# A change to a kernel

A Trainium2 kernel in raw Bass. Each change is traced through the code before it is run; then its result is given, and at the end why.

## The inputs

From the reference program:

~~~python
D_MODEL = 1024
BATCH = 1
SEQ = 256
DEPTH = 2
CHUNK = 64
DN_HEADS = 8
DN_DK = 128
DN_DV = 128
DN_WIDTH = DN_HEADS * DN_DK
CONV_K = 4
SA_HEADS = 8
SA_HD = 128
SA_WIDTH = SA_HEADS * SA_HD
IDX_HEADS = 8
IDX_HD = 64
TOPK_MAX = 256
Q_BLOCK = 128
XA_HEADS = 4
XA_HD = 256
XA_WIDTH = XA_HEADS * XA_HD
N_MEM = 256
ROPE_THETA = 500000.0
ROPE_DIV = 4
D_FF = ((8 * D_MODEL // 3 + 255) // 256) * 256
N_BRANCH = 3
NORM_EPS = 1e-6
IN_SIZES = (DN_WIDTH, DN_WIDTH, DN_HEADS * DN_DV, DN_HEADS * DN_DV, DN_HEADS, DN_HEADS,
            SA_WIDTH, SA_WIDTH, SA_WIDTH, IDX_HEADS * IDX_HD, IDX_HD, IDX_HEADS,
            XA_WIDTH, N_BRANCH * D_MODEL)
N_IN = sum(IN_SIZES)
GRID_W = 64
CTX_LEN = 256
N_EVEN = (DEPTH + 1) // 2
N_ODD = DEPTH // 2
N_MOD = 6
EPS = 1e-6
ROPE_BASE = 10000.0
POOL_WINDOWS = (2, 4, 8, 16)
POOL_GROUP = D_MODEL // 16
POOL_WIDTH = POOL_GROUP * len(POOL_WINDOWS)
DIFF_HEAD_DIM = 64
DIFF_V_DIM = 2 * DIFF_HEAD_DIM
MLA_HEADS = D_MODEL // 128
def setup_inputs(seed=0):
    out = dict(first_inputs(seed))
    for name, value in second_inputs(seed + 1).items():
        if name != "x":
            out[name + "_2"] = value
    return out
def setup_inputs(seed=0):
    import zlib
    import numpy as np
    out = dict(_drawn_inputs(seed))
    spreads = {}
    factors = {'norm_mem': 5.749,
     'dn_norm': 3.416,
     'mod_b_2': 2.856,
     'pool_scale_2': 2.674,
     'q_norm_g_2': 5.73,
     'kv_norm_g_2': 4.273}
    for name, (base, spread) in spreads.items():
        noise = np.random.default_rng([zlib.crc32(name.encode()), seed]).standard_normal(out[name].shape)
        drawn = base * np.exp(spread * noise) if base else spread * noise
        out[name] = __import__('jax').numpy.asarray(drawn.astype(out[name].dtype))
    for name, factor in factors.items():
        out[name] = (out[name] * factor).astype(out[name].dtype)
    return out
~~~

## The kernel

This version passes the check below. Parts that the changes do not touch are left out, as marked.

~~~python
import math
from contextlib import ExitStack
import numpy as np
import concourse.bass as bass
from concourse import mybir
F32 = mybir.dt.float32
I32 = mybir.dt.int32
F32R = mybir.dt.float32r
ACT = mybir.ActivationFunctionType
ALU = mybir.AluOpType
AXX = mybir.AxisListType.X
P = 128
D = 1024
KT = D // P
T = 256
# ... lines 16 to 105 left out
    at, off = {}, 0
    for name, a in parts.items():
        at[name] = (off, a.shape[1])
# ... lines 109 to 119 left out
    count = np.zeros((P, 2, T), np.float32)
# ... lines 121 to 140 left out
    def sem(self, stage):
        if stage not in self.sems:
            self.sems[stage] = self.ctx.enter_context(self.nc.semaphore(stage))
            self.counted[stage] = 0
        return self.sems[stage]
# ... lines 146 to 151 left out
    def at(self, stage, tag):
        return self.sem(stage), self.value(stage, tag)
# ... lines 154 to 166 left out
    def count(self, stage=None, tag=None, by=1):
        stage = stage or f"{self.name}_step"
        n = self.c.advance(stage, by)
        if tag is not None:
            self.c.found[(stage, tag)] = n
        self.latest = (stage, n)
        return self.c.sem(stage), by
# ... lines 174 to 195 left out
class Stream:
    def __init__(self):
        self.phases, self.total = {}, 0
        self.split, self.split_total = {}, 0
    def add(self, name, source, n, width=SLAB, first=0, split=False):
        self.phases[name] = (source, self.total, n, width, first)
        self.total += n
        if split:
            self.split[name] = self.split_total
# ... lines 205 to 212 left out
        at = sync.value_load(slab_of[0:1, r:r + 1], min_val=0, max_val=EXPERT_SLABS * (NE - 1))
# ... lines 214 to 243 left out
def gemm_tensor(te, stream, name, ring, tag, rhs, cols, tiles=KT):
# ... lines 245 to 303 left out
def norm_vector(ve, tag, src, gain, root, out, tiles, cols, streams=None):
# ... lines 305 to 309 left out
    for at, g, _ in parts:
# ... lines 311 to 316 left out
        for at, _, shift in parts:
# ... lines 318 to 387 left out
def att_vector(ve, tag, units, P_of, mx, sm, scale, combine=None):
# ... lines 389 to 407 left out
        at = 0
# ... lines 409 to 423 left out
    def back(u):
# ... lines 425 to 437 left out
        else:
# ... lines 439 to 442 left out
            ins = nc.vector.scalar_tensor_tensor(out=s[:, 0, 0:nk], in0=s[:, 0, 0:nk], scalar=r[:, 0:1],
                                                 in1=s[:, 1, 0:nk], op0=ALU.mult, op1=ALU.subtract)
# ... lines 445 to 493 left out
def rounded_tensor(te, stream, name, rounded):
    _, g0, _, _, _ = stream.phases[name]
    s0 = stream.split[name]
    nc, c = te.c.nc, te.c
    high, low = rounded
    def products(q, turn, pairs):
# ... lines 500 to 506 left out
        last.then_inc(c.sem("split_used"), 1)
    return products
def round_high(sc, stream, name, ring, high):
    _, g0, _, _, _ = stream.phases[name]
    s0 = stream.split[name]
    nc, c = sc.c.nc, sc.c
    def step(q, turn):
        g, s = g0 + q, s0 + q
        sc.eng.wait_ge(c.sem(f"slab_loaded{g % RING}"), (turn + (g // RING + 1)) * 16)
        if s >= 3:
            sc.eng.wait_ge(c.sem("split_used"), turn * RING + (s - 2))
        nc.scalar.activation(high[:, s % 3, :], ring[:, g % RING, :], ACT.Copy).then_inc(c.sem("high_ready"), 1)
    return step
def round_low(eng, stream, name, ring, rounded, subtract):
    _, g0, _, _, _ = stream.phases[name]
    s0 = stream.split[name]
    c = eng.c
    high, low = rounded
    def step(q, turn):
        g, s = g0 + q, s0 + q
        eng.eng.wait_ge(c.sem("high_ready"), turn * RING + (s + 1))
        subtract(low[:, s % 3, :], ring[:, g % RING, :], high[:, s % 3, :], ALU.subtract)\
            .then_inc(c.sem(f"slab_done{g % RING}"), 1)
    return step
def split_vector(ve, tag, src, high, low):
    nc = ve.c.nc
    ve.eng.wait_ge(*ve.last())
    nc.vector.tensor_copy(high, src).then_inc(*ve.count())
    ve.eng.wait_ge(*ve.last())
    nc.vector.tensor_tensor(low, src, high, ALU.subtract).then_inc(*ve.count("split", tag))
def split_gemm_tensor(te, stream, name, tag, rounded, x, cols=T, part=None):
# ... lines 538 to 540 left out
    products = rounded_tensor(te, stream, name, rounded)
# ... lines 542 to 560 left out
def split_gemm_read(rd, stream, name, tag, read, copy_slab=None, part=None):
    _, g0, n, _, _ = stream.phases[name]
    first, end = part or (0, n)
    s0 = stream.split[name]
# ... lines 565 to 570 left out
    if turns:
        with rd.eng.Fori(0, turns) as turn:
            for u in range(RING):
                rd.eng.wait_ge(c.sem("split_used"), turn * RING + (s0 + u + 1))
# ... lines 575 to 578 left out
    for i in range(max(first, turns * RING), end):
        rd.eng.wait_ge(c.sem("split_used"), s0 + i + 1)
# ... lines 581 to 583 left out
def split_gemm_rest(eng, stream, name, ring, rounded, subtract):
    _, _, n, _, _ = stream.phases[name]
    rest_of_slab = round_low(eng, stream, name, ring, rounded, subtract)
# ... lines 587 to 593 left out
def ffn_tensor(te, stream, name, tag, rounded, x, hidden, steps):
    c = te.c
    products = rounded_tensor(te, stream, name, rounded)
# ... lines 597 to 620 left out
def ffn_scalar(sc, stream, name, tag, ring, high, silu, steps):
    nc, c = sc.c.nc, sc.c
    u0 = stream.split[name]
# ... lines 624 to 627 left out
    def silu_of(f, turn):
        sc.eng.wait_ge(c.sem("split_used"), turn * RING + (u0 + max(3 * f + 1, 2)))
# ... lines 630 to 648 left out
def ffn_vector(ve, stream, name, tag, ring, rounded, silu, exact, hidden, tick, steps, weight=None):
# ... lines 650 to 659 left out
    rest_of_slab = round_low(ve, stream, name, ring, rounded, nc.vector.tensor_tensor)
    def hidden_of(f, turn, expert):
# ... lines 662 to 674 left out
        nc.vector.tensor_tensor(hl, h, hh, ALU.subtract).then_inc(c.sem("hidden_ready"), 1)
# ... lines 676 to 699 left out
    ve.latest = ("hidden_ready", h0 + steps)
# ... lines 701 to 715 left out
def experts_tensor(te, stream, rounded, picked, acted, hid, rows_out, spots, ident):
    _, g0, _, _, _ = stream.phases["moe"]
    s0 = stream.split["moe"]
    nc, c = te.c.nc, te.c
    mm = nc.tensor.matmul
    high, low = rounded
# ... lines 722 to 726 left out
    def gate_up(r, n, turn):
        for s in range(4):
# ... lines 729 to 738 left out
            last.then_inc(c.sem("split_used"), 1)
    def turned(r, n, turn):
        te.eng.wait_ge(c.sem("moe_hidden"), turn * 2 + (MOE_CHUNKS * r + n + 1))
        for _, j, at, rows in tiles_of(r):
# ... lines 743 to 746 left out
    def down(r, n, turn):
# ... lines 748 to 750 left out
        for f in range(2):
# ... lines 752 to 760 left out
            last.then_inc(c.sem("split_used"), 1)
# ... lines 762 to 782 left out
def experts_scalar(sc, stream, ring, high, acted, hid, rows_out, row_w):
    _, g0, _, _, _ = stream.phases["moe"]
    s0 = stream.split["moe"]
    nc, c = sc.c.nc, sc.c
    def copy_slab(q, turn):
        sc.eng.wait_ge(c.sem(f"slab_loaded{(g0 + q) % RING}"), (turn * 2 + ((g0 + q) // RING + 1)) * 16)
        sc.eng.wait_ge(c.sem("split_used"), turn * 12 + (s0 + q - 2))
        nc.scalar.activation(high[:, (s0 + q) % 3, :], ring[:, (g0 + q) % RING, :], ACT.Copy).then_inc(c.sem("high_ready"), 1)
    def silu_of(r, n, turn):
        sc.eng.wait_ge(c.sem("split_used"), turn * 12 + (s0 + expert_slab(r, n, 3, False) + 1))
        if MOE_CHUNKS * r + n >= 2:
            sc.eng.wait_ge(c.sem("moe_turned"), turn * 2 + (MOE_CHUNKS * r + n - 1))
        for _, j, at, rows in tiles_of(r):
# ... lines 796 to 800 left out
        for _, j, at, rows in tiles_of(r):
# ... lines 802 to 804 left out
    def rows_high(r):
        sc.eng.wait_ge(c.sem("split_used"), s0 + (r + 1) * EXPERT_SLABS)
        if r:
            sc.eng.wait_ge(c.sem("moe_scattered"), 4 * r)
        for n, j, at, rows in tiles_of(r):
# ... lines 810 to 832 left out
def experts_vector(ve, stream, ring, rounded, acted, hid, rows_out, row_w, add):
    _, g0, _, _, _ = stream.phases["moe"]
    s0 = stream.split["moe"]
    nc, c = ve.c.nc, ve.c
    high, low = rounded
    tt = nc.vector.tensor_tensor
    def rest_of_slab(q, turn):
        ve.eng.wait_ge(c.sem("high_ready"), turn * 12 + (s0 + q + 1))
        tt(low[:, (s0 + q) % 3, :], ring[:, (g0 + q) % RING, :], high[:, (s0 + q) % 3, :], ALU.subtract)\
# ... lines 842 to 844 left out
        for _, j, at, rows in tiles_of(r):
# ... lines 846 to 848 left out
    def hidden_low(r, n, turn):
        ve.eng.wait_ge(c.sem("moe_high"), turn * 2 + (MOE_CHUNKS * r + n + 1))
        for _, j, at, rows in tiles_of(r):
            ps = c.banks[4 + 2 * ((r + n) % 2) + j][:, 0:T].rearrange("p (f n) -> p f n", f=2)
            hh, hl = (a[:, (r + n) % 2, j, :, 0:rows] for a in hid)
            last = tt(hl, ps[:, :, 0:rows], hh, ALU.subtract)
        last.then_inc(c.sem("moe_split"), 1)
    def rows_low(r):
        ve.eng.wait_ge(c.sem("moe_rows_high"), r + 1)
        for n, j, at, rows in tiles_of(r):
            for half in range(2):
                cols = slice(512 * half, 512 * (half + 1))
                last = nc.vector.scalar_tensor_tensor(out=rows_out[1][0:rows, j, cols], in0=c.banks[2 * j + half][0:rows, :],
                                                      scalar=row_w[0:rows, n:n + 1], in1=rows_out[0][0:rows, j, cols],
                                                      op0=ALU.mult, op1=ALU.subtract)
# ... lines 864 to 899 left out
def program(nc, dram, known):
    ctx = ExitStack()
    c = Counts(nc, ctx, known)
    with ctx:
# ... lines 904 to 911 left out
        hn = sb("hn", [P, KT, T])
        squares_at = -(-nc.sbuf_base // 32) * 32
        squares = sb("squares", [P, KT * T])
        root = sb("root", [P, 512])
        rope = sb("rope", [P, 4, T])
        small = sb("small", [P, 640])
        tick = sb("tick", [P, 8])
        eps = sb("eps", [P, 4])
        mods = sb("mods", [P, DEPTH, 48, 2])
        cond = sb("cond", [P, KT, 2])
        arena_at = nc.sbuf_base
        arena = sb("arena", [P, 33 * T + 28 * T + 8 * 2048 + 1536])
        A = arena[:, 0:33 * T].rearrange("p (k t) -> p k t", t=T)
        Bq = arena[:, 33 * T:61 * T].rearrange("p (k t) -> p k t", t=T)
        W = arena[:, 61 * T:]
        k = {n: consts[:, o:o + w] for n, (o, w) in CAT.items()}
        v = {n: vecs[:, o:o + w] for n, (o, w) in VAT.items()}
        def area(i, n=2048, off=0):
            return W[:, i * 2048 + off:i * 2048 + off + n]
        sq8 = squares[:, :].rearrange("p (k t) -> p k t", t=T)
        KB, KD, VB, M, X, Pl, Y, AT = [area(i).rearrange("p (a b) -> p a b", b=P) for i in range(8)]
        MK = squares[:, :].rearrange("p (a b) -> p a b", b=P)
        DEC, DECT, EGB = [area(8, 512, 512 * i) for i in range(3)]
        WT, UU = M, Pl
        states = [area(n, 1024).rearrange("p (h v) -> p h v", v=P) for n in (6, 0)]
        VN = area(6, 1024, 1024).rearrange("p (h v) -> p h v", v=P)
        conv = [area(6).rearrange("p (k t) -> p k t", t=T), area(4).rearrange("p (k t) -> p k t", t=T), sq8]
        stok = small[:, 0:256].rearrange("p (a f) -> p a f", f=P)
        sm = lambda o, n: small[:, 256 + o:256 + o + n]
        beta, gneg, y0, y1, y2, gate = sm(0, 16), sm(16, 8), sm(24, 16), sm(40, 16), sm(56, 16), sm(72, 16)
        graw, gexp, bexp, iw = sm(88, 64), sm(152, 64), sm(216, 16), sm(232, 16)
        mx = sm(248, 6).rearrange("p (a b) -> p a b", b=2)
        smx = sm(254, 6).rearrange("p (a b) -> p a b", b=2)
        m8 = sm(264, 8)
        nrm = sm(272, 48)
        C = W[:, 0:24 * T].rearrange("p (k t) -> p k t", t=T)
        att_p = W[:, 6144:6144 + 3 * 1024].rearrange("p (r s k) -> p r s k", r=3, s=2)
        att_t = W[:, 9216:9216 + 3 * 512].rearrange("p (r k) -> p r k", r=3)
        vtok = W[:, 10752:12800].rearrange("p (a n) -> p a n", a=2)
        merged = W[:, 12800:14848].rearrange("p (k t) -> p k t", t=T)
        memn = merged
        ixk = W[:, 0:256]
        score = [A[:, 32, 0:P], W[:, 256:512]]
        relu = W[:, 512:1536].rearrange("p (r s k) -> p r s k", r=2, s=2)
        work = W[:, 1536:1792]
        negm = [A[:, 32, P:T], W[:, 1792:2048]]
        ropet = W[:, 16896:17920].rearrange("p (r s k) -> p r s k", r=2, s=2)
        def rounded(name, at, *shape):
            return nc.alloc_sbuf_tensor_at(name, [P, *shape], F32R, offset=arena_at + 4 * at)
        ffn_w = (rounded("ffn_w_high", 12288, 3, SLAB), rounded("ffn_w_low", 15360, 3, SLAB))
        w_at = 61 * T
        first_w = (rounded("first_w_high", w_at + 4096, 3, SLAB), rounded("first_w_low", w_at + 14336, 3, SLAB))
# ... lines 964 to 970 stand in the diff
        even_w = (rounded("even_w_high", 22528, 3, SLAB), rounded("even_w_low", 25600, 3, SLAB))
        even_x = (rounded("even_x_high", 8192, KT, 2 * T), rounded("even_x_low", 4096, KT, 2 * T))
        merged_x = (rounded("merged_high", w_at + 14848, KT, T), rounded("merged_low", w_at + 12800, KT, T))
        branch_tmp = W[:, 12288:12800].rearrange("p (a t) -> p a t", a=2)
        gates_w = (rounded("gates_w_high", w_at + 2048, 3, SLAB), rounded("gates_w_low", w_at + 5120, 3, SLAB))
        hidden = (rounded("hidden_high", 18432, 2, T), rounded("hidden_low", 18944, 2, T))
        ffn_x = [(rounded(f"ffn_x_high{s}", at, KT, T), rounded(f"ffn_x_low{s}", at + 2048, KT, T))
                 for s, at in enumerate((19456, 24576))]
        silu = arena[:, 23552:24064].rearrange("p (a t) -> p a t", a=2)
        exact = arena[:, 24064:24576].rearrange("p (a t) -> p a t", a=2)
        mtmp = W[:, 0:512].rearrange("p (a t) -> p a t", a=2)
        P_of = lambda u: att_p[:, u % 3]
        PT_of = lambda u: att_t[:, u % 3]
        T2 = 2 * T
        def room(at, tiles, cols):
            return arena[:, at:at + tiles * cols].rearrange("p (k t) -> p k t", t=cols)
        H, hn2, sq2 = room(0, KT, T2), room(4096, KT, T2), room(8192, KT, T2)
        Z = room(12288, 20, T2)
        att_p2 = arena[:, 22528:25600].rearrange("p (r s k) -> p r s k", r=3, s=2)
        att_t2 = arena[:, 25600:27136].rearrange("p (r k) -> p r k", r=3)
        vtok2 = arena[:, 27136:30208].rearrange("p (a n) -> p a n", a=4)
        pools = [arena[:, 30208 + 1088 * i:30208 + 1088 * (i + 1)].rearrange("p (s e t) -> p s e t", s=2, e=2) for i in range(3)]
        Zo, cqn, ckvn = room(12288, 7, T2), room(15872, 4, T), room(16896, 2, T2)
        QN, KV = room(17920, 12, T), room(20992, 16, T2)
        att_p3 = arena[:, 4096:7168].rearrange("p (r s k) -> p r s k", r=3, s=2)
        att_t3 = arena[:, 29184:30720].rearrange("p (r k) -> p r k", r=3)
        vtok3 = arena[:, 8192:12288].rearrange("p (a n) -> p a n", a=4)
        def placed(name, at, *shape):
            return nc.alloc_sbuf_tensor_at(name, [P, *shape], F32R, offset=at)
        n_rows = ROWS_AT[NE]
        xtok = (placed("xtok_high", x_at, 2, D), placed("xtok_low", squares_at, 2, D))
        rows_out = (placed("rows_high", x_at, 2, D), placed("rows_low", squares_at, 2, D))
        hid = (placed("hid_high", hn_at, 2, 2, 2, P), placed("hid_low", hn_at + 4096, 2, 2, 2, P))
        picked = (rounded("picked_high", 4096, KT, n_rows), rounded("picked_low", 4096 + KT * n_rows, KT, n_rows))
        moe_at = 4096 + 2 * KT * n_rows
        moe_w = (rounded("moe_w_high", moe_at, 3, SLAB), rounded("moe_w_low", moe_at + 3072, 3, SLAB))
        spots = rounded("spots", moe_at + 6144, len(TILES), T)
        dispatch = rounded("dispatch", moe_at + 6144, 2, n_rows)
        act_at = moe_at + 6144 + len(TILES) * T
        acted = arena[:, act_at:act_at + 1024].rearrange("p (a j n) -> p a j n", a=2, j=2)
        scr = arena[:, act_at:act_at + 1024]
        grid = scr[:, 0:128].rearrange("p (a e j) -> p a e j", a=2, e=NE)
        grid_eq = scr[:, 128:256].rearrange("p (a e j) -> p a e j", a=2, e=NE)
        spread5 = scr[:, 256:576].rearrange("p (v r e) -> p v r e", v=5, r=NE)
        keys8 = scr[:, 576:640].rearrange("p (e j) -> p e j", e=NE)
        hot = scr[:, 640:704].rearrange("p (r e) -> p r e", r=NE)
        kept = arena[:, act_at + 1024:act_at + 1024 + 256]
        five, ranked = kept[:, 0:40].rearrange("p (v e) -> p v e", v=5), kept[:, 40:80].rearrange("p (v r) -> p v r", v=5)
        chosen, key, rank_of = kept[:, 80:96], kept[:, 96:104], kept[:, 104:112]
        row_w = kept[:, 112:112 + len(TILES)]
        slab_of = kept[:, 128:136].bitcast(I32)
        w_pair = rounded("w_pair", act_at + 1024 + 256, 2, NE, 2)
# ... lines 1023 to 1060 left out
        stream = Stream()
        for l in range(DEPTH):
            stream.add(f"dn{l}", dram["w_in"][l], 33, split=True)
            stream.add(f"sa{l}", dram["w_in"][l], 28, first=33, split=True)
            stream.add(f"mod{l}0", dram["mod_w"][l], MODS - 18)
            stream.add(f"mem{l}", dram["w_mem"][l], 16, split=True)
            stream.add(f"mod{l}1", dram["mod_w"][l], 11, first=MODS - 18)
            stream.add(f"xq{l}", dram["w_in"][l], 8, first=61, split=True)
            stream.add(f"mod{l}2", dram["mod_w"][l], 7, first=MODS - 7)
            stream.add(f"gates{l}", dram["w_in"][l], 24, first=69, split=True)
            stream.add(f"branch{l}", dram["w_branch"][l], 24, split=True)
            stream.add(f"out{l}", dram["w_out"][l], 8, split=True)
            stream.add(f"ffn{l}", dram["w_ffn"][l], 3 * FT, split=True)
        stream.add("even_in", dram["even_in"], 20, split=True)
        stream.add("even_out", dram["even_out"], 8)
        for s in range(2):
            stream.add(f"even_ffn{s}", dram["even_ffn"], 3 * FT, split=True)
        stream.add("odd_in", dram["odd_in"], 7)
        stream.add("uq", dram["w_uq"], 12, width=512)
        stream.add("ukv", dram["w_ukv"], 16, width=256)
        stream.add("odd_out", dram["odd_out"], 8)
        stream.add("moe", dram["moe"], EXPERT_SLABS * NE, split=True)
        def sa_units(l):
            units = []
            for p in range(NP2):
                for h in range(0, SAH, 2):
                    nk = P * (p + 1)
                    units.append(dict(
                        logits=[[((i * 256), nk, [(Bq[:, h + i, p * P:(p + 1) * P], Bq[:, SAH + h + i, 0:nk])])
                                 for i in range(2)]],
                        nk=nk, subs=2, mask=negm[p][:, 0:nk], turn=[(i, kt) for i in range(2) for kt in range(p + 1)],
                        out=lambda pt, h=h, p=p: [
                            (i * P, [(vtok[:, kt, (h + i) * P:(h + i + 1) * P],
                                      pt[:, (i * (p + 1) + kt) * P:(i * (p + 1) + kt + 1) * P])
                                     for kt in range(p + 1)]) for i in range(2)],
                        dst=(Bq[:, 2 * SAH + h:2 * SAH + h + 2, p * P:(p + 1) * P], 256)))
            return units
        def xa_units(l):
            units = []
            for p in range(NP2):
                for h in range(0, XAH, 2):
                    units.append(dict(
                        logits=[[(i * 256, T, [(C[:, 2 * (h + i) + d, p * P:(p + 1) * P], C[:, 8 + 2 * (h + i) + d, :])
                                               for d in range(2)]) for i in range(2)]],
                        nk=T, subs=2, mask=None, turn=[(i, kt) for i in range(2) for kt in range(2)],
                        out=lambda pt, h=h: [
                            ((2 * i + d) * P, [(vtok[:, kt, (2 * (h + i) + d) * P:(2 * (h + i) + d + 1) * P],
                                                pt[:, (2 * i + kt) * P:(2 * i + kt + 1) * P]) for kt in range(2)])
                            for i in range(2) for d in range(2)],
                        dst=(C[:, 2 * h:2 * h + 4, p * P:(p + 1) * P], 512)))
            return units
        block = ctx.enter_context(nc.Block())
        @block.sync
        def _(sync):
            sy = Engine(c, sync, "sync")
            sync.dma_start(consts[:, :], dram["consts"]).then_inc(*sy.count("const_loaded", "all", 16))
            sync.dma_start(vecs[:, :], dram["vecs"]).then_inc(*sy.count("vec_loaded", "all", 16))
            sync.dma_start(x[:, :, :], dram["x"]).then_inc(*sy.count("x_loaded", "all", 16))
            load_stream(sync, stream, ring, c)
            load_experts(sync, stream, ring, c, slab_of)
        @block.gpsimd
        def _(pool):
            po = Engine(c, pool, "pool")
            pool.dma_start(root[:, 0:T].bitcast(I32), dram["pos"][0, :].partition_broadcast(P)).then_inc(*po.count("pos_loaded", "all", 16))
            for l in range(DEPTH):
                split_gemm_rest(po, stream, f"sa{l}", ring, first_w, nc.gpsimd.tensor_tensor)
                pool.wait_ge(*c.full(("o", l, NCH - 1)))
# ... lines 1128 to 1133 stand in the diff
                    else:
                        pool.wait_ge(*c.empty((("xa", l), "mixed", 3)))
                    nc.gpsimd.tensor_copy(branch_x[b][0][:, :, :], src).then_inc(*po.count("branch_high", (l, b)))
                    pool.wait_ge(*c.at("branch_high", (l, b)))
                    nc.gpsimd.tensor_tensor(branch_x[b][1][:, :, :], src, branch_x[b][0][:, :, :], ALU.subtract)\
                        .then_inc(*po.count("branch_split", (l, b)))
            pool.wait_ge(*c.at("x_new", (DEPTH - 1, "out")))
            for dst, name in ((H[:, :, T:T2], "ctx"), (rope[:, :, :].rearrange("p a t -> p (a t)"), "tables2"),
                              (rot_ax, "rot_ax"), (pool_w, "pool_w")):
                pool.dma_start(dst, dram[name]).then_inc(*po.count("second_loaded", "all", 16))
            for a in pools:
                nc.gpsimd.memset(a.rearrange("p s e t -> p (s e t)"), 0.0).then_inc(*po.count("pools_cleared", "all"))
            pool.wait_ge(*c.at("result", "x"))
            pool.dma_start(dram["y"], x[:, :, :]).then_inc(*po.count("stored", "y", 16))
            pool.wait_ge(*c.at("stored", "y"))
        @block.tensor
        def _(pe):
            te = Tensor(c, pe)
            pe.wait_ge(*c.at("const_loaded", "all"))
            ident, mm = k["ident"], nc.tensor.matmul
            te.in_turn = BANKS - 1
            pe.wait_ge(*c.at("cond_silu", "all"))
            pe.wait_ge(*te.take("mods", bank=BANKS - 1))
            mod_bank, mod_next = te.bank, [0] * DEPTH
            def some_mods(l, count):
                for i in range(mod_next[l], mod_next[l] + count):
                    part = (i >= MODS - 18) + (i >= MODS - 7)
                    _, g0, _, _, first = stream.phases[f"mod{l}{part}"]
                    g = g0 + i - first
                    pe.wait_ge(c.sem(f"slab_loaded{g % RING}"), 16 * (g // RING + 1))
                    at = 2 * (MODS * l + i)
                    for j in range(KT):
                        last = mm(mod_bank[:, at:at + 2], ring[:, g % RING, j * P:(j + 1) * P], cond[:, j, :],
                                  start=j == 0, stop=j == KT - 1)
                    last.then_inc(c.sem(f"slab_done{g % RING}"), 1)
                mod_next[l] += count
            for l in range(DEPTH):
                norm_tensor(te, k, ("mix", l), sq8, KT, T)
                pe.wait_ge(*c.at("split", ("mix", l)))
                split_gemm_tensor(te, stream, f"dn{l}", l, first_w, first_x)
                sa_slabs = lambda *part: split_gemm_tensor(te, stream, f"sa{l}", l, first_w, first_x, part=part)
                sa_slabs(0, SA_PARTS[0])
                pe.wait_ge(*c.empty((f"dn{l}", l, 32)))
                pe.wait_ge(*te.take(("narrow", l)))
                ps = te.bank
                for p in range(NP2):
                    last = nc.tensor.transpose(ps[:, p * P:(p + 1) * P], A[:, 32, p * P:(p + 1) * P], ident)
                last.then_inc(*te.filled(("narrow", l)))
                for g in range(2):
                    sa_slabs(SA_PARTS[g] + 2 * g, SA_PARTS[g + 1])
                    pe.wait_ge(*c.at("squared", ("l2", l, g)))
# ... lines 1185 to 1295 left out
                        pe.wait_ge(*te.take(("ws", l, ch, j)))
                        ps = te.bank
                        for i in range(4):
                            h = 4 * j + i
                            last = mm(ps[rows, i * P:(i + 1) * P], WT[:, 8 * p + h, rows], S[:, h, :], start=True, stop=True)
                        last.then_inc(*te.filled(("ws", l, ch, j)))
                    if ch == 0:
                        pe.wait_ge(*c.at("qdec", (l, 3)))
                    pe.wait_ge(*te.take(("o", l, ch)))
                    o_bank = te.bank
                    for h in range(DNH):
                        mm(o_bank[:, h * 64:(h + 1) * 64], S[:, h, :], A[:, h, ch * 64:(ch + 1) * 64], start=h == 0, stop=False, skip_group_check=True)
                    for j in ROPE_AT[ch]:
                        rope_product(j)
                    some_mods(l, MODS_AT[5])
                    pe.wait_ge(*c.at("vnew", (l, ch)))
                    if ch < NCH - 1:
                        for j in range(2):
                            pe.wait_ge(*te.take(("su", l, ch, j)))
                            ps = te.bank
                            for i in range(4):
                                h = 4 * j + i
                                last = mm(ps[:, i * P:(i + 1) * P], KD[rows, 8 * p + h, :], VN[rows, h, :], start=True, stop=True)
                            last.then_inc(*te.filled(("su", l, ch, j)))
                    for h in range(DNH):
                        last = mm(o_bank[:, h * 64:(h + 1) * 64], VN[rows, h, :], AT[rows, 8 * p + h, rows], start=False, stop=h == DNH - 1, skip_group_check=True)
                    last.then_inc(*te.filled(("o", l, ch)))
                pe.wait_ge(*c.at("squared", ("o2", l)))
                token_sums(te, k, ("o2", l), sq8, DNH, NP2)
                for j in range(4):
                    kt, h0 = j // 2, 4 * (j % 2)
                    pe.wait_ge(*c.empty((f"sa{l}", l, 16 + h0 + 3)))
                    pe.wait_ge(*te.take(("svt", l, j)))
                    ps = te.bank
                    for i in range(4):
                        last = nc.tensor.transpose(ps[:, i * P:(i + 1) * P], Bq[:, 16 + h0 + i, kt * P:(kt + 1) * P], ident)
                    last.then_inc(*te.filled(("svt", l, j)))
                token_spread(te, k, ("o2", l), nrm, DNH, NP2, 2)
                some_mods(l, MODS_AT[6])
                pe.wait_ge(*c.at("index_rope", l))
                for p in range(NP2):
                    for j in range(4):
                        pe.wait_ge(*te.take(("score", l, p, j)))
                        ps = te.bank
                        r = slice(64 * (j % 2), 64 * (j % 2) + 64)
                        for i in range(2):
                            last = mm(ps[:, i * T:i * T + P * (p + 1)], Bq[r, 24 + 2 * (j // 2) + i, p * P:(p + 1) * P], ixk[r, 0:P * (p + 1)], start=True, stop=True)
                        last.then_inc(*te.filled(("score", l, p, j)))
                some_mods(l, MODS - 18 - mod_next[l])
                norm_tensor(te, k, ("mem", l), sq8, KT, T)
                pe.wait_ge(*c.at("split", ("mem", l)))
                split_gemm_tensor(te, stream, f"mem{l}", l, mem_w, mem_x)
                pe.wait_ge(*c.at("roped", (l, 9)))
                pe.wait_ge(*c.empty(("svt", l, 3)))
                att_tensor(te, k, ("sa", l), sa_units(l), P_of, PT_of, ident, lambda: some_mods(l, 1))
                pe.wait_ge(*c.at("split", ("late", l)))
                split_gemm_tensor(te, stream, f"xq{l}", l, mem_w, late_x)
                for j in range(4):
                    kt, h0 = j // 2, 4 * (j % 2)
                    pe.wait_ge(*c.empty((f"mem{l}", l, 8 + h0 + 3)))
                    pe.wait_ge(*te.take(("mvt", l, j)))
                    ps = te.bank
                    for i in range(4):
                        last = nc.tensor.transpose(ps[:, i * P:(i + 1) * P], C[:, 16 + h0 + i, kt * P:(kt + 1) * P], ident)
                    last.then_inc(*te.filled(("mvt", l, j)))
                pe.wait_ge(*c.empty((f"xq{l}", l, 7)))
                pe.wait_ge(*c.empty(("mvt", l, 3)))
                att_tensor(te, k, ("xa", l), xa_units(l), P_of, PT_of, ident, lambda: some_mods(l, 1))
                split_gemm_tensor(te, stream, f"gates{l}", l, gates_w, late_x)
                _, g0, _, _, _ = stream.phases[f"branch{l}"]
                products = rounded_tensor(te, stream, f"branch{l}", gates_w)
                for b in range(3):
                    pe.wait_ge(*c.at("branch_split", (l, b)))
                for i in range(24):
                    xh, xl = branch_x[i % 3]
                    pe.wait_ge(*te.take(("branch", l, i), bank=(g0 + i) % RING))
                    products(i, 0, [(te.bank[:, 0:T], kk, xh[:, kk, :], xl[:, kk, :], kk == 0, kk == KT - 1) for kk in range(KT)])
                pe.wait_ge(*c.at("merged_split", (l, KT - 1)))
                split_gemm_tensor(te, stream, f"out{l}", l, gates_w, merged_x)
                norm_tensor(te, k, ("ffn", l), sq8, KT, T)
                pe.wait_ge(*c.at("split", ("ffn", l)))
                ffn_tensor(te, stream, f"ffn{l}", l, ffn_w, ffn_x[0], hidden, FT)
            norm_tensor(te, k, "final", sq8, KT, T)
            te.in_turn = BANKS
            pe.wait_ge(*c.at("lam_prod", "all"))
            pe.wait_ge(*te.take("lam"))
            ps = te.bank
            mm(ps[:, 0:2], k["ones"], lamb[:, 0:2], start=True, stop=True).then_inc(*te.filled("lam"))
            norm_tensor(te, k, "e1", sq2, KT, T2)
            pe.wait_ge(*c.at("split", "e1"))
            split_gemm_tensor(te, stream, "even_in", 0, even_w, even_x, T2)
            pe.wait_ge(*c.at("second_loaded", "all"))
            for j in range(6):
                pe.wait_ge(*c.empty(("even_in", 0, 2 + 2 * j + 1)))
                pe.wait_ge(*te.take(("axial", j)))
                ps = te.bank
                mm(ps[:, :].rearrange("p (a t) -> p a t", a=2), rot_ax, Z[:, 2 + 2 * j:4 + 2 * j, 0:T], start=True, stop=True).then_inc(*te.filled(("axial", j)))
            for kt in range(4):
                for j in range(2):
                    pe.wait_ge(*c.empty(("even_in", 0, 19)))
                    pe.wait_ge(*te.take(("evt", kt, j)))
                    ps = te.bank
                    for i in range(3):
                        last = nc.tensor.transpose(ps[:, i * P:(i + 1) * P], Z[:, 14 + 3 * j + i, kt * P:(kt + 1) * P], ident)
                    last.then_inc(*te.filled(("evt", kt, j)))
            pe.wait_ge(*c.at("pooled", "all"))
            for j in range(2):
                pe.wait_ge(*te.take(("pool", j)))
                ps = te.bank
                mm(ps[:, :], pool_w[:, j * P:(j + 1) * P], Z[:, j, :], start=True, stop=True).then_inc(*te.filled(("pool", j)))
# ... lines 1406 to 1414 left out
            for n in range(2):
                pe.wait_ge(*c.at("split", ("e2", n)))
# ... lines 1417 to 1451 left out
            for p in range(NP2):
                for i in range(KT):
                    last = mm(ps[:, 8 * p:8 * p + 8], hn[:, i, p * P:(p + 1) * P], v["router"][:, 8 * i:8 * i + 8], start=i == 0, stop=i == KT - 1)
            last.then_inc(*te.filled("router"))
            for p in range(NP2):
                for j in range(2):
                    pe.wait_ge(*te.take(("xtok", p, j)))
                    ps = te.bank
                    for i in range(4):
                        last = nc.tensor.transpose(ps[:, i * P:(i + 1) * P], hn[:, 4 * j + i, p * P:(p + 1) * P], ident)
# ... lines 1462 to 1501 left out
        def _(act):
# ... lines 1503 to 1513 left out
            for l in range(DEPTH):
# ... lines 1515 to 1598 left out
                norm_scalar(sc, ("mem", l), memn[:, :, :], sq8, root, KT, T)
                split_gemm_read(sc, stream, f"mem{l}", l, lambda i, ps: af(tile_of(C, 8 + i), ps[:, 0:T], ACT.Copy),
                                round_high(sc, stream, f"mem{l}", ring, mem_w[0]))
# ... lines 1602 to 1679 left out
        def _(dve):
            ve = Engine(c, dve, "vector")
            def summed(name):
                return c.sem("split_used"), stream.split[name] + stream.phases[name][2]
# ... lines 1684 to 1710 left out
            for l in range(DEPTH):
                if l:
                    dve.wait_ge(*ve.last())
                norm_vector(ve, ("mix", l), x, v["norm_mix"][:, 8 * l:8 * l + 8], root, hn, KT, T)
                split_vector(ve, ("mix", l), hn[:, :, :], first_x[0][:, :, :], first_x[1][:, :, :])
# ... lines 1716 to 1776 left out
                for g in range(4):
# ... lines 1778 to 1783 left out
                    for i in range(4):
                        gc = graw[:, 4 * g + i:4 * g + i + 1]
                        ts(dec[:, i, :], per(ps)[:, i, :], gc, 0.0, ALU.subtract, ALU.max)
                        ins = ts(dect[:, i, :], per(ps)[:, i, :], gc, 0.0, ALU.subtract, ALU.min)
# ... lines 1788 to 1806 left out
                    tt(Pl[:, s4, :], k["ident"].unsqueeze(1).to_broadcast([P, 4, P]), mk, ALU.subtract).then_inc(*ve.count("inv0", (l, g)))
                dve.wait_ge(*ve.last())
                for lev in range(1, 6):
# ... lines 1810 to 1814 left out
                    for g in range(4):
# ... lines 1816 to 1820 left out
                        ins = tt(X[:, s4, :], X[:, s4, :], per(ps), ALU.subtract)
                        if lev < 5:
# ... lines 1823 to 1825 left out
                            ins = tt(Pl[:, s4, :], Pl[:, s4, :], per(ps), ALU.subtract)
# ... lines 1827 to 1854 left out
                for ch in range(NCH):
                    p, r = ch // 2, 64 * (ch % 2)
                    rows = slice(r, r + 64)
                    for j in range(2):
# ... lines 1859 to 1864 left out
                        tt(VN[rows, hs, :], UU[rows, 8 * p + 4 * j:8 * p + 4 * j + 4, :], per(ps)[rows], ALU.subtract).then_inc(*ve.emptied(("ws", l, ch, j)))
                    dve.wait_ge(*ve.last())
                    nc.vector.memset(tick[:, 0:1], 0.0).then_inc(*ve.count("vnew", (l, ch)))
                    if ch < NCH - 1:
                        if ch:
                            dve.wait_ge(*c.full(("o", l, ch - 1)))
                        else:
                            dve.wait_ge(*c.full(("w", l, 3)))
                        for j in range(2):
                            dve.wait_ge(*c.full(("su", l, ch, j)))
                            ps = c.bank(("su", l, ch, j))
                            for i in range(4):
                                h = 4 * j + i
                                cd = gexp[:, 32 + 16 * (ch % 2) + 8 * p + h:][:, 0:1]
                                ins = stt(out=states[1 - ch % 2][:, h, :], in0=states[ch % 2][:, h, :], scalar=cd, in1=per(ps)[:, i, :], op0=ALU.mult, op1=ALU.add)
                            ins.then_inc(*ve.emptied(("su", l, ch, j)))
                        dve.wait_ge(*ve.last())
                        nc.vector.memset(tick[:, 0:1], 0.0).then_inc(*ve.count("state", (l, ch + 1)))
                    for j in ROPE_AT[ch]:
                        rope_step(j)
                token_inverse(ve, ("o2", l), nrm, 32)
                dve.wait_ge(*c.at("z_silu", l))
                o = A[:, 16:24, :]
                for j in range(4):
                    dve.wait_ge(*c.full(("spread", ("o2", l), j)))
                    at = A[:, 16 + 2 * j:18 + 2 * j, :].rearrange("p a t -> p (a t)")
                    stt(out=at, in0=at, scalar=v["dn_norm"][:, l:l + 1], in1=c.bank(("spread", ("o2", l), j))[:, :],
                        op0=ALU.mult, op1=ALU.mult).then_inc(*ve.emptied(("spread", ("o2", l), j)))
                dve.wait_ge(*ve.last())
                tt(A[:, 24:32, :], A[:, 24:32, :], o, ALU.mult).then_inc(*ve.count("dn_done", l))
                dve.wait_ge(*ve.last())
                for p in range(NP2):
                    nk = P * (p + 1)
                    for j in range(4):
                        dve.wait_ge(*c.empty(("score", l, p, j)))
                        for i in range(2):
                            h = 2 * (2 * (j // 2) + i) + j % 2
                            prev = k["admit"][:, P * p:P * p + nk] if h == 0 else score[p][:, 0:nk]
                            dve.wait_ge(*ve.last())
                            stt(out=score[p][:, 0:nk], in0=relu[:, (4 * p + j) % 2, i, 0:nk], scalar=iw[:, 8 * p + h:8 * p + h + 1],
                                        in1=prev, op0=ALU.mult, op1=ALU.add).then_inc(*ve.count("scored", (l, 4 * p + j)))
                norm_vector(ve, ("mem", l), memn, v["norm_mem"][:, 8 * l:8 * l + 8], root, memn, KT, T)
                split_vector(ve, ("mem", l), memn[:, :, :], mem_x[0][:, :, :], mem_x[1][:, :, :])
                for p in range(NP2):
                    nk = P * (p + 1)
                    for n in range(TOPK // 8):
                        src = score[p] if n == 0 else work
                        dve.wait_ge(*ve.last())
                        nc.vector.max(m8, src[:, 0:nk]).then_inc(*ve.count())
                        dve.wait_ge(*ve.last())
                        nc.vector.match_replace(work[:, 0:nk], m8, src[:, 0:nk], TAKEN).then_inc(*ve.count())
                    dve.wait_ge(*ve.last())
                    ts(negm[p][:, 0:nk], work[:, 0:nk], 10 * NEG * 1e7, -NEG, ALU.is_le, ALU.mult).then_inc(*ve.count())
                    dve.wait_ge(*ve.last())
# ... lines 1919 to 1925 stand in the diff
                s0 = stream.split[f"branch{l}"]
                _, g0, _, _, _ = stream.phases[f"branch{l}"]
                rest_of_slab = round_low(ve, stream, f"branch{l}", ring, gates_w, tt)
                for q in range(3):
                    rest_of_slab(q, 0)
                dve.wait_ge(*c.empty((f"gates{l}", l, 23)))
                for n in range(KT):
                    for b in range(3):
                        i = 3 * n + b
                        dve.wait_ge(c.sem("split_used"), s0 + i + 1)
                        dst = merged[:, n, :] if b == 0 else branch_tmp[:, b - 1, :]
                        if b:
                            dve.wait_ge(*ve.last())
                        tt(dst, c.banks[(g0 + i) % RING][:, 0:T], A[:, 8 * b + n, :], ALU.mult).then_inc(*ve.emptied(("branch", l, i)))
                        if i + 3 < 3 * KT:
                            rest_of_slab(i + 3, 0)
                    for b in range(2):
                        dve.wait_ge(*ve.last())
                        tt(merged[:, n, :], merged[:, n, :], branch_tmp[:, b, :], ALU.add).then_inc(*ve.count("merged", (l, n)))
                    dve.wait_ge(*ve.last())
                    copy(merged_x[0][:, n, :], merged[:, n, :]).then_inc(*ve.count())
                    dve.wait_ge(*ve.last())
                    tt(merged_x[1][:, n, :], merged[:, n, :], merged_x[0][:, n, :], ALU.subtract).then_inc(*ve.count("merged_split", (l, n)))
                def add_x(i, ps):
                    return tt(x[:, i, :], x[:, i, :], ps[:, 0:T], ALU.add)
                split_gemm_rest(ve, stream, f"out{l}", ring, gates_w, tt)
                split_gemm_read(ve, stream, f"out{l}", l, add_x)
                dve.wait_ge(*ve.last())
                nc.vector.memset(tick[:, 0:1], 0.0).then_inc(*ve.count("x_new", (l, "out")))
                norm_vector(ve, ("ffn", l), x, v["norm_ffn"][:, 8 * l:8 * l + 8], root, hn, KT, T)
                split_vector(ve, ("ffn", l), hn[:, :, :], ffn_x[0][0][:, :, :], ffn_x[0][1][:, :, :])
                ffn_vector(ve, stream, f"ffn{l}", l, ring, ffn_w, silu, exact, hidden, tick, FT)
                dve.wait_ge(*summed(f"ffn{l}"))
                for b in range(4):
                    xx = x[:, 2 * b:2 * b + 2, :]
                    tt(xx, xx, c.banks[b][:, :].rearrange("p (a t) -> p a t", a=2), ALU.add).then_inc(*ve.emptied((l, "ffn", b)))
                dve.wait_ge(*ve.last())
                nc.vector.memset(tick[:, 0:1], 0.0).then_inc(*ve.count("x_new", (l, "ffn")))
            norm_vector(ve, "final", x, v["norm_final"], root, H, KT, T)
            dve.wait_ge(*ve.last())
            tt(lamb[:, 0:1], v["lam"][:, 0:1], v["lam"][:, 1:2], ALU.mult).then_inc(*ve.count())
            tt(lamb[:, 1:2], v["lam"][:, 2:3], v["lam"][:, 3:4], ALU.mult).then_inc(*ve.count("lam_prod", "all"))
            g = stream.phases[f"mod{DEPTH - 1}2"][1] + 6
            dve.wait_ge(c.sem(f"slab_done{g % RING}"), g // RING + 1)
            tt(mods[:, :, :, :].rearrange("p l n s -> p (l n) s"),
               c.banks[BANKS - 1][:, 0:2 * DEPTH * MODS].rearrange("p (n s) -> p n s", s=2),
               v["mod_b"].unsqueeze(2).to_broadcast([P, DEPTH * MODS, 2]), ALU.add).then_inc(*ve.emptied("mods"))
            dve.wait_ge(*c.empty("lam"))
            dve.wait_ge(*ve.last())
            stt(out=lamb[:, 4:5], in0=lamb[:, 2:3], scalar=LAM_INIT, in1=lamb[:, 3:4], op0=ALU.add, op1=ALU.subtract).then_inc(*ve.count())
            for n, (l, at, g) in enumerate(((0, 1, "norm1"), (0, 4, "norm2"), (1, 1, "norm1"), (1, 4, "norm2"))):
                for s in range(2):
# ... lines 1978 to 1987 left out
            split_vector(ve, "e1", hn2, even_x[0][:, :, :], even_x[1][:, :, :])
# ... lines 1989 to 2026 left out
            for s in range(2):
                for r, a in zip(two_rows, (sa, sb_)):
                    ins = tt(zz[r, s], a[r, s, :, 8:264], zz[r, s], ALU.subtract)
# ... lines 2030 to 2052 left out
            for n in range(2):
                split_vector(ve, ("e2", n), hn2[:, :, n * T:(n + 1) * T], ffn_x[n][0][:, :, :], ffn_x[n][1][:, :, :])
# ... lines 2055 to 2088 left out
            norm_vector(ve, "o2", H, None, root, hn, KT, T, streams(3, 1, 3)[0:1])
# ... lines 2090 to 2128 left out
            for p in range(NP2):
                for j in range(2):
                    dve.wait_ge(*c.at("xtok_rounded", (p, j)))
                    ps = c.bank(("xtok", p, j))
                    tt(xtok[1][:, p, 512 * j:512 * (j + 1)], ps[:, :], xtok[0][:, p, 512 * j:512 * (j + 1)], ALU.subtract).then_inc(*ve.emptied(("xtok", p, j)))
# ... lines 2134 to 2152 left out
            for part in range(2):
# ... lines 2154 to 2158 left out
                if part:
                    copy(w_pair[:, :, :, 0], ranked[:, 2:4, :]).then_inc(*ve.count())
                    dve.wait_ge(*ve.last())
                    ins = tt(w_pair[:, :, :, 1], ranked[:, 2:4, :], w_pair[:, :, :, 0], ALU.subtract)
# ... lines 2163 to 2190 left out
def lay_out(i):
    sizes = (1024, 1024, 1024, 1024, 8, 8, 1024, 1024, 1024, 512, 64, 8, 1024, 3072)
    at = np.concatenate([[0], np.cumsum(sizes)])
# ... lines 2194 to 2211 left out
    out["mem"] = features_first(np.asarray(i["mem"])[0])
# ... lines 2213 to 2283 left out
~~~

## The check

Each version is built for the chip and then run in the instruction-level simulator with its race detector on. The run must end, and the outputs must be finite and agree with the reference within bounds. A version can fail by a data race, a semaphore race, a deadlock, NaN or inf, wrong values, a read of memory that it has not written, or a refusal by the build. The simulator fills memory that was never written with NaN and refuses most reads of bytes that still belong to an earlier tile.

## Change 1, to the kernel above

~~~diff
--- before.py
+++ after.py
@@ -964,7 +964,7 @@
         first_x = (rounded("first_x_high", w_at, KT, T), rounded("first_x_low", w_at + 2048, KT, T))
         mem_w = (rounded("mem_w_high", 0, 3, SLAB), rounded("mem_w_low", 3072, 3, SLAB))
         mem_x = (rounded("mem_x_high", w_at + 14848, KT, T), rounded("mem_x_low", w_at + 12800, KT, T))
-        late_x = (rounded("late_x_high", w_at + 14848, KT, T), rounded("late_x_low", 8448, KT, T))
+        late_x = (rounded("late_x_high", w_at + 14848, KT, T), rounded("late_x_low", w_at + 12800, KT, T))
         branch_x = [(rounded("delta_high", 12544 - 2048, KT, T), rounded("delta_low", 24 * T, KT, T)),
                     (rounded("sparse_high", w_at + 8192, KT, T), rounded("sparse_low", 49 * T, KT, T)),
                     (rounded("memory_high", w_at + 10240, KT, T), rounded("memory_low", w_at, KT, T))]
@@ -1128,6 +1128,10 @@
                 pool.dma_start(memn[:, :, :], dram["mem"]).then_inc(*po.count("mem_loaded", l, 16))
                 pool.wait_ge(*c.at("dn_done", l))
                 split_gemm_rest(po, stream, f"mem{l}", ring, mem_w, nc.gpsimd.tensor_tensor)
+                pool.wait_ge(c.sem("split_used"), stream.split[f"mem{l}"] + 16)
+                nc.gpsimd.tensor_copy(late_x[0][:, :, :], hn[:, :, :]).then_inc(*po.count("late_high", l))
+                pool.wait_ge(*c.at("late_high", l))
+                nc.gpsimd.tensor_tensor(late_x[1][:, :, :], hn[:, :, :], late_x[0][:, :, :], ALU.subtract).then_inc(*po.count("split", ("late", l)))
                 for b, src in enumerate((A[:, 24:32, :], Bq[:, 16:24, :], C[:, 0:8, :])):
                     if b == 0:
                         pool.wait_ge(*c.at("sparse_done", l))
@@ -1919,7 +1923,6 @@
                     ts(negm[p][:, 0:nk], negm[p][:, 0:nk], NEG, None, ALU.add).then_inc(*ve.count())
                 att_vector(ve, ("sa", l), sa_units(l), P_of, mx, smx, P ** -0.5)
                 dve.wait_ge(*c.at("sparse_done", l))
-                split_vector(ve, ("late", l), hn[:, :, :], late_x[0][:, :, :], late_x[1][:, :, :])
                 split_gemm_rest(ve, stream, f"xq{l}", ring, mem_w, tt)
                 att_vector(ve, ("xa", l), xa_units(l), P_of, mx, smx, 1.0 / 16)
                 split_gemm_rest(ve, stream, f"gates{l}", ring, gates_w, tt)
~~~

### Trace

1. Hunks in order.
 - Hunk 1: `late_x_low` moves from arena word 8448 to `w_at + 12800`, with shape [P, 8, 256] (2048 words).
 - Hunk 2: Pool gains a wait on `split_used`, a `tensor_copy` of `hn` into `late_x[0]` counted as `late_high`, a wait on it, and a subtract into `late_x[1]` counted on stage `split`, tag `("late", l)`.
 - Hunk 3: Vector loses `split_vector(ve, ("late", l), ...)`, including its two waits on `ve.last()` and its two increments.

2. Space: `late_x_low` covers W words 12800 to 14848 and `late_x_high` 14848 to 16896. These are exactly the `mem_x` ranges. `vtok` ends at 12800, `att_p` and `att_t` lie in 6144 to 10752, and `ropet` starts at 16896. None of these buffers overlaps them.

3. Can Pool overwrite `mem_x` while TensorE reads it? The `mem` phase has 16 slabs, and `last.then_inc(c.sem("split_used"), 1)` fires on each slab's last product. The wait at `stream.split[f"mem{l}"] + 16` therefore comes after the last read of `mem_x`. Closed by that wait.

4. Is `late_x` overwritten before its readers end? `merged` shares words 12800 to 14848, and Vector writes it first after `dve.wait_ge(*c.empty((f"gates{l}", l, 23)))`, so the gates products have finished. `sparse_high`, `memory_high` and `memory_low` lie at W 8192 to 12288 and 0 to 2048, so they are clear of it.

5. Is `hn` settled when Pool reads it? Vector wrote it for `("mix", l)`, and `split_vector` waits `ve.last()` before the split. Pool has already passed `dn_done`, much later on Vector. The next printed write is the `ffn` norm, behind the gates, which need `late_x`. Operands are SBUF only, and the subtract waits on `late_high`. The data side holds.

6. Next, the semaphore values. `sem(stage)` makes one semaphore and one `self.counted[stage]` per stage name. `count` does `n = self.c.advance(stage, by)` and then `self.c.found[(stage, tag)] = n`. Neither the semaphore nor the call carries an engine name, so every engine that counts on `split` shares one running number. The body of `advance` is left out; its arguments are only the stage and the step.

7. In what order is that number handed out? The block functions stand in the order sync, gpsimd, tensor, act, vector. Before the change, the printed `split` counts come from `ve.count("split", tag)` inside `split_vector`, in Vector's own order: `("mix",0)` 1, `("mem",0)` 2, `("late",0)` 3, and so on. Tag order and execution order agreed because one engine did them all.

8. After the change Pool's body is emitted before Vector's. Its loop over `DEPTH = 2` counts `("late",0)` as 1 and `("late",1)` as 2. Vector then counts `("mix",0)` as 3, `("mem",0)` as 4 and `("ffn",0)` as 5. `at` hands these found values to the waits, wherever TensorE is emitted.

9. Run layer 0. Vector finishes `norm_vector(ve, ("mix", 0), ...)` and `split_vector`, so the semaphore goes 0 to 1. TensorE is at `pe.wait_ge(*c.at("split", ("mix", l)))`, which now asks for 3. Two more increments are needed.

10. Can Pool supply them? Its `("late",0)` increment stands behind `pool.wait_ge(*c.full(("o", l, NCH - 1)))`, `dn_done` and `split_used` at the end of `mem0`. All need TensorE to run `dn0`, `sa0`, the chunk loop and `mem0`, which come after the blocked wait.

11. Can Vector supply them? Its next split is `("mem",0)`, after `dn_done` and the score steps, which wait on banks that TensorE fills. The semaphore stays at 1. TensorE waits for 3, Pool waits on TensorE, and Vector waits on TensorE.

12. Could the removed Vector waits matter first? The following `split_gemm_rest` for `xq` waits `high_ready` for each slab before subtracting, so nothing leaned on the removed block's waits. Besides, that stretch is never reached.

13. Weighing: addresses, reads and Pool's data ordering hold. The shared `split` stage is the fault: increments from two engines are numbered in emission order, which is not the order of execution. A semaphore race on `split` is a lesser possibility, since Pool's increment never executes. The stall at layer 0's first split wait occurs on every schedule, so the forecast is a hang.

Verdict before the run: it deadlocks (chance of passing: 4 in 100).

### Result

The version deadlocked.

~~~text
DeadlockException: Deadlock detected!
simulate(): machine quiescent with 7 timeline(s) still parked — deadlock:
  Core 0: ACT waits for PE, PE waits for PL, PL waits for ACT.
  The program has branches, so an instruction said to be still to come may never run.
  Core 0: ACT is stuck at I-25968 (FusedRegOps, just before kernel.py:1522): split_used (Sem121) is 0 and must be >= 1. PE I-2204 (Matmult, kernel.py:506) would add 1, but comes 27 instructions after I-2171, where PE is stuck; 493 more instructions would add to it.
  Core 0: PE is stuck at I-2171 (RegisterMove, just after kernel.py:291): split (Sem123) is 1 and must be >= 3. PL I-2038 (TensorTensor, kernel.py:1134) would add 1, but comes 36 instructions after I-1969, where PL is stuck; 9 more instructions would add to it.
  Core 0: PL is stuck at I-1969 (TensorTensor, kernel.py:528): high_ready (Sem117) is 3 and must be >= 34. ACT I-16299 (Activation, kernel.py:518) would add 1, but comes 4 instructions after I-25968, where ACT is stuck; 532 more instructions would add to it.
  Core 0: DVE is stuck at I-20756 (TensorTensor, kernel.py:528): high_ready (Sem117) is 3 and must be >= 4. ACT I-16299 (Activation, kernel.py:518) would add 1, but comes 4 instructions after I-25968, where ACT is stuck; 532 more instructions would add to it.
  Core 0: SP is stuck at I-25783 (FusedRegOps, just before kernel.py:229): slab_done3 (Sem112) is 0 and must be >= 1. PL I-1969 (TensorTensor, kernel.py:528) would add 1, but PL is stuck at it; 104 more instructions would add to it.
~~~

## Trying a fix

Steps 6 to 11 found it: PE holds `split` at 1 but needs 3, because Pool's two `late` counts take 1 and 2 at emission. Pool's completed split needs its own stage, and TensorE's `late` wait must name it; the other printed `split` counts are Vector's.

~~~diff
--- before.py
+++ after.py
@@ -1132,5 +1132,5 @@
                 nc.gpsimd.tensor_copy(late_x[0][:, :, :], hn[:, :, :]).then_inc(*po.count("late_high", l))
                 pool.wait_ge(*c.at("late_high", l))
-                nc.gpsimd.tensor_tensor(late_x[1][:, :, :], hn[:, :, :], late_x[0][:, :, :], ALU.subtract).then_inc(*po.count("split", ("late", l)))
+                nc.gpsimd.tensor_tensor(late_x[1][:, :, :], hn[:, :, :], late_x[0][:, :, :], ALU.subtract).then_inc(*po.count("late_split", l))
                 for b, src in enumerate((A[:, 24:32, :], Bq[:, 16:24, :], C[:, 0:8, :])):
                     if b == 0:
@@ -1353,5 +1353,5 @@
                 pe.wait_ge(*c.empty(("svt", l, 3)))
                 att_tensor(te, k, ("sa", l), sa_units(l), P_of, PT_of, ident, lambda: some_mods(l, 1))
-                pe.wait_ge(*c.at("split", ("late", l)))
+                pe.wait_ge(*c.at("late_split", l))
                 split_gemm_tensor(te, stream, f"xq{l}", l, mem_w, late_x)
                 for j in range(4):
~~~

Vector alone then counts `split`, so `("mix", 0)` is 1 again, and `late_split` counts 1 and 2 in Pool's own order. TensorE reaches `late_x` only after Pool's subtract, and Pool writes it only after the `mem` products. One more semaphore is used. The remaining risk is a left-out wait on the old tag or a left-out access to W words 12800 to 16896; the printed ranges show none, so a pass is likely. Chance of passing: 88 in 100.

The patched version passed the check.

The run confirms the repair as one patch, not run on a chip. It cures the fault: both edits belong together, and Pool still makes the late split. "the printed ranges show none" is too broad: `VN`, `AT` and `merged` share those W words, though Pool's wait on `("o", l, NCH - 1)` follows the last printed reads of `VN` and `AT`. The forecast's "Vector alone" rests partly on left-out lines.

## Why change 1 failed

Rule, from `sem(stage)` and `count`: one total per stage name, taken in the order in which the engine bodies are written, so a wait means its tag only where the increments that it counts can all run before it, and each increment numbered later comes after them or after the wait. Before the change Vector alone made the printed `split` counts. A chip would hang too: the Trainium skill's page on debugging hangs lists an unsatisfiable set of semaphore waits as a cause.

The trace in hindsight. The forecast of a hang was right. Steps 6 to 9 decided it and hold.

Steps 10 and 11 name later waits than the ones met. Pool is already stuck in the `sa0` `split_gemm_rest`, and Vector at its fourth slab, both through ACT's `split_used` wait.

Step 6 could not see `advance`; the printed demand for 3 bears out the numbering of step 8. Step 5's claim about `hn` rests partly on left-out lines; the patched version keeps that access and passes the check. The lesser doubt of a semaphore race on `split` was not reached, and the patched version has no second engine in the printed counts of that stage.

To carry over. When a change moves a counted increment to another engine, check whether its stage is also counted by any other engine, and compare the order in which the bodies hand out the totals with the order in which the increments run.
